# A change to a kernel

A Trainium2 kernel in Tile. Each change is traced through the code before it is run; then its result is given, and at the end why.

## The inputs

From the reference program:

~~~python
D_MODEL = 1024
BATCH = 1
SEQ = 256
DEPTH = 2
D_FF = 2816
CONV_K = 4
SSM_EXPAND = 2
SSM_INNER = SSM_EXPAND * D_MODEL
SSM_HEAD_DIM = 64
SSM_HEADS = SSM_INNER // SSM_HEAD_DIM
SSM_GROUPS = 4
SSM_STATE = 128
SSM_CONV_DIM = SSM_INNER + 2 * SSM_GROUPS * SSM_STATE
SSM_CHUNK = 128
DN_HEADS = 8
DN_HEAD_K = 128
DN_HEAD_V = 128
DN_K_DIM = DN_HEADS * DN_HEAD_K
DN_V_DIM = DN_HEADS * DN_HEAD_V
DN_CONV_DIM = 2 * DN_K_DIM + DN_V_DIM
DN_CHUNK = 64
IN_SPLIT_SIZES = (SSM_INNER, SSM_CONV_DIM, SSM_HEADS,
                  DN_CONV_DIM, DN_V_DIM, DN_HEADS, DN_HEADS,
                  D_MODEL, D_MODEL)
IN_DIM = sum(IN_SPLIT_SIZES)
EPS = 1e-6
kernel_name = "hybrid_ssd_gdn_macaron_trunk"
_drawn_inputs = setup_inputs
def setup_inputs(seed: int = 0) -> dict:
    key = jax.random.key(seed)
    k = jax.random.split(key, 23)
    f32 = jnp.float32
    def dense(kk, shape, fan_in):
        return jax.random.normal(kk, shape, f32) * fan_in ** -0.5
    def gain(kk, shape):
        return 1.0 + 0.02 * jax.random.normal(kk, shape, f32)
    def dt_bias(kk, shape):
        u = jax.random.uniform(kk, shape, f32)
        dt = jnp.exp(u * (math.log(0.1) - math.log(1e-3)) + math.log(1e-3))
        return dt + jnp.log(-jnp.expm1(-dt))
    def a_log(kk, shape):
        return jnp.log(jax.random.uniform(kk, shape, f32, 1.0, 16.0))
    L = DEPTH
    return {
        "x": jax.random.normal(k[0], (BATCH, SEQ, D_MODEL), f32),
        "ffn1_norm": gain(k[1], (L, D_MODEL)),
        "ffn1_w_in": dense(k[2], (L, D_MODEL, 2 * D_FF), D_MODEL),
        "ffn1_w_out": dense(k[3], (L, D_FF, D_MODEL), D_FF),
        "mix_norm": gain(k[4], (L, D_MODEL)),
        "w_in": dense(k[5], (L, D_MODEL, IN_DIM), D_MODEL),
        "ssm_conv_w": dense(k[6], (L, CONV_K, SSM_CONV_DIM), CONV_K),
        "ssm_conv_b": 0.02 * jax.random.normal(k[7], (L, SSM_CONV_DIM), f32),
        "ssm_dt_bias": dt_bias(k[8], (L, SSM_HEADS)),
        "ssm_a_log": a_log(k[9], (L, SSM_HEADS)),
        "ssm_d": 1.0 + 0.1 * jax.random.normal(k[10], (L, SSM_HEADS), f32),
        "ssm_norm": gain(k[11], (L, SSM_INNER)),
        "ssm_w_branch": dense(k[12], (L, SSM_INNER, D_MODEL), SSM_INNER),
        "dn_conv_w": dense(k[13], (L, CONV_K, DN_CONV_DIM), CONV_K),
        "dn_dt_bias": dt_bias(k[14], (L, DN_HEADS)),
        "dn_a_log": a_log(k[15], (L, DN_HEADS)),
        "dn_norm": gain(k[16], (L, DN_HEAD_V)),
        "dn_w_branch": dense(k[17], (L, DN_V_DIM, D_MODEL), DN_V_DIM),
        "w_out": dense(k[18], (L, D_MODEL, D_MODEL), D_MODEL),
        "ffn2_norm": gain(k[19], (L, D_MODEL)),
        "ffn2_w_in": dense(k[20], (L, D_MODEL, 2 * D_FF), D_MODEL),
        "ffn2_w_out": dense(k[21], (L, D_FF, D_MODEL), D_FF),
        "final_norm": gain(k[22], (D_MODEL,)),
    }
def setup_inputs(seed=0):
    import zlib
    import numpy as np
    out = dict(_drawn_inputs(seed))
    spreads = {}
    factors = {'ffn1_norm': 3.879,
     'ssm_conv_b': 2.948,
     'ssm_norm': 17.561,
     'dn_norm': 29.208,
     'ffn2_norm': 5.748,
     'final_norm': 7.957}
    for name, (base, spread) in spreads.items():
        noise = np.random.default_rng([zlib.crc32(name.encode()), seed]).standard_normal(out[name].shape)
        drawn = base * np.exp(spread * noise) if base else spread * noise
        out[name] = __import__('jax').numpy.asarray(drawn.astype(out[name].dtype))
    for name, factor in factors.items():
        out[name] = (out[name] * factor).astype(out[name].dtype)
    return out
~~~

## The kernel

This version passes the check below. Parts that the changes do not touch are left out, as marked.

~~~python
from contextlib import ExitStack
import concourse.bass as bass
import concourse.tile as tile
from concourse import mybir
from concourse._compat import with_exitstack
F32 = mybir.dt.float32
F32R = mybir.dt.float32r
I32 = mybir.dt.int32
AF = mybir.ActivationFunctionType
ALU = mybir.AluOpType
AX = mybir.AxisListType
PSUM = bass.MemoryType.PSUM
DRAM = bass.MemoryType.DRAM
P = 128
D = 1024
S = 256
DEPTH = 2
FF = 2816
EPS = 1e-6
KT = D // P
FC = FF // 256
GS = 4
LPW = 48 * 5 + 16 + 1
RPW = 112
CW = 7 * P
PRI = 400
NRAW = 5
NSPL = 5
START = 2
PLACES = 6 * [40]
TURN = (17, 19)
FFN = "f" + 8 * "c" + "A" + 4 * "c" + "A" + 4 * "c" + "A" + 2 * "c" + "A" + 2 * "c" + "BdBBBddddd"
PAIRS = [(1, 2), (3, 4), (5, 6), (7, 8)]
DIRECT = [0, 1, 18, 19, 20, 21]
ORDER = """
# ... lines 36 to 40 left out
def trunk_kernel(ctx, tc, x, wst, wsm, norms, lpar, rpar, cst, out):
    nc = tc.nc
    V, A, G, PE = nc.vector, nc.scalar, nc.gpsimd, nc.tensor
    cpool = ctx.enter_context(tc.tile_pool(name="cpool", bufs=1))
    wpool = ctx.enter_context(tc.tile_pool(name="wpool", bufs=1))
    slots = ctx.enter_context(tc.tile_pool(name="slots", bufs=1))
    s2 = ctx.enter_context(tc.tile_pool(name="s2", bufs=9))
    sm = ctx.enter_context(tc.tile_pool(name="sm", bufs=1))
    accp = ctx.enter_context(tc.tile_pool(name="accp", bufs=4, space=PSUM))
    trp = ctx.enter_context(tc.tile_pool(name="trp", bufs=4, space=PSUM))
    dram = ctx.enter_context(tc.tile_pool(name="dram", bufs=2, space=DRAM))
    def act(o, i, func=AF.Copy, **kw):
        return A.activation(out=o, in_=i, func=func, **kw)
    def tt(o, a, b, op):
        return V.tensor_tensor(out=o, in0=a, in1=b, op=op)
    def stt(o, a, s, b, op0, op1):
        return V.scalar_tensor_tensor(out=o, in0=a, scalar=s, in1=b, op0=op0, op1=op1)
    def ts(o, a, s1, op0, sc2=None, op1=None):
        if op1 is None:
            return V.tensor_scalar(out=o, in0=a, scalar1=s1, scalar2=None, op0=op0)
        return V.tensor_scalar(out=o, in0=a, scalar1=s1, scalar2=sc2, op0=op0, op1=op1)
    def f(ap):
        return ap.bitcast(F32)
    def tmp2(name):
        return s2.tile([P, 512], F32, tag="s2", name=name)
    def trb(name):
        return trp.tile([P, 512], F32, tag="tr", name=name)
    def accb(name):
        return accp.tile([P, 512], F32, tag="acc", name=name)
    def small(shape, name, bufs=2):
        return sm.tile(shape, F32, tag=name, name=name, bufs=bufs)
# ... lines 72 to 74 left out
    def plan_plain(j, n):
        for i in range(j, j + n):
            stream.append(("w", i))
            plan.append(("d", [len(stream) - 1], len(stream)))
        return j + n
# ... lines 80 to 117 left out
    n_forms = len(plan)
    state = {"loaded": 0, "prepped": 0, "taken": 0, "last": None, "hold": False, "behind": {}, "late": {}, "first": 0, "turns": {}, "first_chunk": False, "cap": n_forms}
    raws, halves = {}, {}
    def tile_of(i):
        return wst[i // 2, :, (i % 2) * 1024 :][:, 0:1024]
    def add_to(r, i):
        G.dma_start(out=r[:], in_=tile_of(i), accum_op=ALU.add)
    def load(j):
        kind, i = stream[j][:2]
# ... lines 127 to 129 left out
        if kind == "y":
            r = slots.tile([P, 1024], F32, tag=f"y{state['first']}", name="wsum")
            state["first"] = (state["first"] + 1) % 4
        else:
            r = wpool.tile([P, 1024], F32, tag="wraw", name="wraw", bufs=NRAW)
        with ExitStack() as behind:
            if kind != "w":
                behind.enter_context(tc.issue_after(state["last"].ins))
            state["last"] = nc.sync.dma_start(r[:], tile_of(i))
        raws[j] = r
    def prep(i):
        kind, js, _ = plan[i]
        hi = wpool.tile([P, 1024], F32R, tag="whi", name="whi", bufs=NSPL)
        lo = wpool.tile([P, 1024], F32R, tag="wlo", name="wlo", bufs=NSPL)
        r = raws[js[0]]
        with ExitStack() as behind:
# ... lines 146 to 148 left out
            if kind in ("q1", "q2"):
                to, by = (raws[k][:] for k in js[1:])
                tt(to, to, by, ALU.add)
            if i in state["late"]:
                behind.enter_context(tc.issue_after(state["late"].pop(i).ins))
            tt(lo[:], r[:], f(hi[:]), ALU.subtract)
        if kind == "q0":
            tt(r[:], r[:], raws[js[2]][:], ALU.add)
# ... lines 157 to 161 left out
    def ahead(key, n, fn):
        while state[key] < n:
            fn(state[key])
            state[key] += 1
    def take():
        j = state["taken"]
        state["taken"] = j + 1
        ahead("loaded", limit[min(j + NSPL, n_forms) - 1], load)
        ahead("prepped", min(j + 1 if state["hold"] else j + NSPL, n_forms, state["cap"]), prep)
        return halves.pop(j)
    def rsqrt(o, v, shape):
        state["pow"] = G.tensor_tensor(out=o, in0=v, in1=mhalf[:, 0:1].to_broadcast(shape), op=ALU.pow)
    def norm_vec(i):
        nw = cpool.tile([P, D], F32, tag="nw", name="nw")
        with tc.issue_after(state["last"].ins):
            nc.sync.dma_start(nw[:], norms[i].partition_broadcast(P))
        return [nw[:, n * 512 : (n + 1) * 512] for n in range(2)]
    h = cpool.tile([P, 2, D], F32, name="h")
    cs = cpool.tile([P, CW], F32, name="cs")
    row = slots.tile([1, D], F32, tag="y0", name="row")
    nc.scalar.dma_start(row[:], norms[0:1, :])
    nc.scalar.dma_start(cs[:, 0:P], cst[:, 0:P])
    for t in range(2):
        for n in range(2):
            nc.sync.dma_start(
                h[:, t, n * 512 : (n + 1) * 512], x[t * P : (t + 1) * P, n * 512 : (n + 1) * 512]
            )
    ahead("loaded", 4, load)
    nc.sync.dma_start(cs[:, P:CW], cst[:, P:CW])
    ident = cs[:, 0:P]
    U = cs[:, P : 2 * P]
    UU = cs[:, P : 3 * P]
    LIMN = cs[:, 3 * P : 3 * P + 64]
    LIMT = cs[:, 3 * P + 64 : 4 * P]
    SEL = [cs[:, 4 * P : 5 * P], cs[:, 5 * P : 6 * P]]
    LAST = cs[:, 6 * P : 7 * P]
    mhalf = cpool.tile([P, 1], F32, name="mhalf")
    V.memset(mhalf[:], -0.5)
    one = cpool.tile([1, P], F32, name="one")
# ... lines 201 to 204 left out
    Y = [cpool.tile([P, 512], F32, name=f"Y{i}") for i in range(2)]
    for y in Y:
        G.memset(y[:], 0.0)
    uW = cpool.tile([P, KT * 2 * S + 64], F32R, name="uW")
    uT = uTh = uTl = None
    places = list(PLACES)
    def place_input():
        nonlocal uT, uTh, uTl
        o = places.pop(0)
        uT = uW[:, o : o + KT * 2 * S].rearrange("p (k o t) -> p k o t", k=KT, o=2)
        uTh, uTl = uT[:, :, 0], uT[:, :, 1]
    def rstd_of(t):
        ss = small([P, 2], "ss")
        for n in range(2):
            junk = tmp2("junk")
            state["square"] = act(junk[:], h[:, t, n * 512 : (n + 1) * 512], AF.Square, scale=1.0 / 32.0, accum_out=ss[:, n : n + 1])
        z = small([P, 2], "zz")
        ts(z[:, 0:1], ss[:, 0:1], ss[:, 1:2], ALU.add, EPS, ALU.add)
        rsqrt(z[:, 1:2], z[:, 0:1], [P, 1])
        return z[:, 1:2]
    def rms_chain(t, nw):
        r = rstd_of(t)
        hns = []
        for n in range(2):
            hn = tmp2("hn")
            ins = stt(hn[:], h[:, t, n * 512 : (n + 1) * 512], r, nw[n], ALU.mult, ALU.mult)
            hns.append(hn)
        def turn(n):
            bank = trb("hnT")
            for k in range(4):
                PE.transpose(bank[:, k * P : (k + 1) * P], hns[n][:, k * P : (k + 1) * P], ident)
            oh = uTh[:, 4 * n : 4 * n + 4, t * P : (t + 1) * P]
            ol = uTl[:, 4 * n : 4 * n + 4, t * P : (t + 1) * P]
            bv = bank[:].rearrange("p (k t) -> p k t", k=4)
            return [act(oh, bv), tt(ol, bv, f(oh), ALU.subtract)]
        return ins, turn
    def norm_first(nw):
        place_input()
        with tc.high_priority(offset=PRI):
            _, turn0 = rms_chain(0, nw)
            ins, turn1 = rms_chain(1, nw)
            state["behind"][0], state["late"][0] = [state["square"].ins], ins
            ahead("prepped", 1, prep)
            with tc.issue_after(state["whi"].ins):
# ... lines 249 to 251 left out
        for i in range(1, 4):
            state["behind"][i] = [done[0].ins]
            state["late"][i] = done[1]
        state["turns"] = {8: (turn0, 1), 11: (turn1, 1)}
        state["first_chunk"] = True
    def norm_in(nw, add):
        place_input()
        for t in range(2):
# ... lines 260 to 273 left out
            else:
                state["behind"][n + 4] = (state["square"].ins, ins.ins)
                state["late"][n + 2] = added
                state["late"][n + 3] = ins
                state["turns"] = {i: (turn, n_) for n_, i in enumerate(TURN)}
                state["cap"] = n + 4
    def mm3(ps, lh, ll, rh, rl, start, stop):
        PE.matmul(ps, lh, rh, start=start, stop=False)
        PE.matmul(ps, lh, rl, start=False, stop=False)
        return PE.matmul(ps, ll, rh, start=False, stop=stop)
    def mm3w(ps, wh, wl, mh, ml, start, stop, cut=False):
        PE.matmul(ps, wh, mh, start=start, stop=False)
        if cut:
            PE.matmul(ps[:, :P], wh, ml[:, :P], start=False, stop=False)
            PE.matmul(ps[:, P:], wh, ml[:, P:], start=False, stop=False)
        else:
            PE.matmul(ps, wh, ml, start=False, stop=False)
        PE.matmul(ps, wl, mh, start=False, stop=stop)
    def tok_chunk(ps, ks):
# ... lines 293 to 298 left out
        for t, k0, (wh, wl) in order:
# ... lines 300 to 307 left out
            for j, (st, mv) in enumerate(three):
                ins = PE.matmul(ps[t][:], st, mv, start=k0 == 0 and j == 0, stop=k0 == KT - 2 and j == 5)
                if i in state["turns"]:
# ... lines 311 to 313 left out
                    if not state["turns"] and state["cap"] < n_forms:
                        state["late"][state["cap"]] = state["input"][1]
                        state["cap"] = n_forms
                i += 1
# ... lines 318 to 360 left out
    def residual(po, nw):
        def add(t):
            banks = [(po[t][n][:], n * 512) for n in range(2)]
            if nw is None and t == 1:
                banks.append((po[2][:, 0:256], 768))
            for bank, c0 in banks:
                hv = h[:, t, c0 : c0 + bank.shape[-1]]
                ins = stt(hv, bank, 0.5, hv, ALU.mult, ALU.add)
            return ins
        if nw is None:
            return add
        norm_in(nw, add)
    def close(po, stat, n_k, nw):
        out_chunks(po, stat, list(range(2)), n_k - 1, group=2)
        out_chunks(po, stat, list(range(2, n_k - NSPL)), n_k - 1)
        state["hold"] = True
        out_chunks(po, stat, list(range(n_k - NSPL, n_k)), n_k - 1, group=NSPL, split=nw is None)
        return residual(po, nw)
    def block_products(todo, begin, end):
        for bank, st, prs in todo:
            wh, wl = take()
            for i, p in enumerate(prs):
                sh, sl = st(p)
                c = slice(i * 512, (i + 1) * 512)
                mm3(bank[:], sh, sl, wh[:, c], wl[:, c], begin and i == 0, end and i == 1)
    def join(pb):
        hv = [[h[:, t, n * 512 : (n + 1) * 512] for n in range(2)] for t in range(2)]
        half, u2, u4, u3, u5 = (tmp2(n) for n in ("half", "u2", "u4", "u3", "u5"))
        def onto(o, u):
            G.dma_start(out=o, in_=u[:], accum_op=ALU.add)
        act(half[:], pb[1][:], scale=0.5)
        onto(hv[0][0], half)
        stt(u2[:], pb[6][:], 0.5, half[:], ALU.mult, ALU.add)
        stt(u4[:], pb[5][:], 0.5, u2[:], ALU.mult, ALU.subtract)
        onto(hv[0][1], u4)
        yield
        stt(u3[:], pb[7][:], 0.5, u2[:], ALU.mult, ALU.add)
        onto(hv[1][0], u3)
        stt(u5[:], pb[5][:], 0.5, u3[:], ALU.mult, ALU.subtract)
        onto(hv[1][1], u5)
        yield
# ... lines 402 to 423 left out
    def ffn(nxt):
        gh = [slots.tile([P, 8, S], F32R, tag=t_, name="gh") for t_ in ("sA", "sB", "sC")]
        gl = [slots.tile([P, 8, S], F32R, tag=t_, name="gl") for t_ in ("sD", "sE", "sF")]
        bsa = slots.tile([P, 2, 2, 3, P], F32R, tag="sG", name="bsa")
        bsb = slots.tile([P, 16, P], F32R, tag="sH", name="bsb")
        bsc = slots.tile([P, 4, 2, P], F32R, tag="sI", name="bsc")
        bsd = s2.tile([P, 2, 2, P], F32R, tag="s2", name="bsd")
        bsb3 = bsb[:, 0:12].rearrange("p (i o j) t -> p i o j t", i=2, o=2)
        bsb1 = bsb[:, 12:16].rearrange("p (i o) t -> p i o t", i=2)
        def sums(p, j):
            q, i = (p - 1) // 2, (p - 1) % 2
            if j < 3:
                b = (bsa[:], bsb3)[q % 2]
                return b[:, i, 0, j, :], b[:, i, 1, j, :]
            b = (bsc[:, 0:2], bsc[:, 2:4], bsb1, bsd[:])[q]
            return b[:, i, 0, :], b[:, i, 1, :]
        def block_sums(p, g2):
            sf = tmp2("sf")
            a11, a21, a12, a22 = (g2[:, j * P : (j + 1) * P] for j in range(4))
            s1, s2_, s3, s4 = (sf[:, j * P : (j + 1) * P] for j in range(4))
            tt(s1, a21, a22, ALU.subtract)
            tt(s3, a11, a21, ALU.subtract)
            tt(s2_, s1, a11, ALU.subtract)
            tt(s4, a12, s2_, ALU.add)
            q, i = (p - 1) // 2, (p - 1) % 2
# ... lines 449 to 452 left out
            act(h1, s4)
            tt(l3, s3v, f(h3), ALU.subtract)
            tt(l1, s4, f(h1), ALU.subtract)
        def split(k0, bv):
            oh = gh[k0 // 8][:, k0 % 8 : k0 % 8 + 2, :]
            ol = gl[k0 // 8][:, k0 % 8 : k0 % 8 + 2, :]
            act(oh, bv)
            tt(ol, bv, f(oh), ALU.subtract)
        def stat(k, t):
            return (gh[k // 8][:, k % 8, t * P : (t + 1) * P], gl[k // 8][:, k % 8, t * P : (t + 1) * P])
# ... lines 463 to 471 left out
        for c in range(FC - 1):
            g2 = tmp2("g2")
            for a in range(2):
                ps = accb("fc")
                chan_chunk(ps, cut or (c, a) == (1, 0))
                cut = False
                sg = s2.tile([P, S], F32, tag="ca", name="sg", bufs=2)
                act(sg[:], ps[:, 0:S], AF.Silu)
                tt(g2[:, a * S : (a + 1) * S], sg[:], ps[:, S : 2 * S], ALU.mult)
                todo = todo[1:]
                if c == 0 and a == 0:
                    bank = trb("gT")
                    for k in range(2):
                        for t in range(2):
                            PE.transpose(bank[:, k * S + t * P : k * S + (t + 1) * P], gt[t][:, k * P : (k + 1) * P], ident)
                    split(0, bank[:].rearrange("p (k t) -> p k t", k=2))
            split(2 * c + 2, g2[:].rearrange("p (k t) -> p k t", k=2))
            if c + 1 <= PAIRS[-1][-1]:
                block_sums(c + 1, g2)
            if todo[0] == "A":
                if not pb:
                    pb.update({i: trb(f"p{i}") for i in (1, 6, 5, 7)})
                four = [
                    (pb[1], lambda p: stat(2 * p, 0), PAIRS[n]),
                    (pb[5], lambda p: sums(p, 0), PAIRS[n]),
                    (pb[7], lambda p: sums(p, 2), PAIRS[n]),
                    (pb[6], lambda p: sums(p, 1), PAIRS[n]),
                ]
                block_products(four, n == 0, n == len(PAIRS) - 1)
                todo, cut = todo[1:], True
                n += 1
        po = [[accb("o"), accb("o")] for _ in range(2)]
        return close_blocks(po, stat, sums, pb, nxt)
    def mixer(l, nxt):
        with tc.issue_after(state["last"].ins):
            wsr = slots.tile([P, KT, 48], F32, tag="y3", name="wsr")
            nc.sync.dma_start(wsr[:], wsm[l])
            rp = cpool.tile([P, RPW], F32, tag="rp", name="rp")
            nc.sync.dma_start(rp[:], rpar[l].partition_broadcast(P))
            lp = cpool.tile([P, LPW], F32, tag="lp", name="lp")
            nc.sync.dma_start(lp[:], lpar[l])
        nxt = norm_vec(nxt)
        snw = lp[:, 240:256]
        dnw = lp[:, 256:257]
        alog = rp[:, 40:80]
        dsk = rp[:, 80:112]
        yz = {}
        open_ = {}
        def tok_unit(key, part, done):
            if part != 1:
                open_[key] = [accb("t0"), accb("t1")]
            tok_chunk(open_[key], range(KT) if part is None else range(4 * part, 4 * part + 4))
            if part != 0:
                for t in range(2):
                    done(t, open_[key][t])
        def z_unit(g, part):
            if part != 1:
                yz[g] = slots.tile([P, 2, 512], F32, tag=f"y{g}", name="yz")
            tok_unit(("z", g), part, lambda t, ps: act(yz[g][:, t, :], ps[:], AF.Silu))
        def conv(ps, ti, dest, bias):
            cp = lp[:, 5 * ti : 5 * ti + 5]
            ca = s2.tile([P, S], F32, tag="ca", name="ca", bufs=2)
            if bias:
                act(ca[:], ps, AF.Identity, scale=cp[:, 3:4], bias=cp[:, 4:5])
            else:
                act(ca[:], ps, AF.Copy, scale=cp[:, 3:4])
            for j in range(1, 4):
                stt(ca[:, j:], ps[:, : S - j], cp[:, 3 - j : 4 - j], ca[:, j:], ALU.mult, ALU.add)
            act(dest, ca[:].rearrange("p (c i) -> p c i", c=4), AF.Silu)
        z_unit(0, None)
        wsc = cpool.tile([P, KT, 2, 48], F32R, tag="wsc", name="wsc")
        with tc.issue_after(state["input"][0].ins), tc.issue_after(state["input"][1].ins):
            act(wsc[:, :, 0], wsr[:])
            tt(wsc[:, :, 1], wsr[:], f(wsc[:, :, 0]), ALU.subtract)
        la = small([P, 2, 40], "la", 1)
        sp = small([P, 2, 40], "sp", 1)
        ac = small([P, 2, 40], "ac", 1)
        dq = small([P, 2, 16], "dq", 1)
        pq = small([P, 2, 4, 4], "pq", 1)
        rows = sm.tile([40, 2, P], F32, tag="rows", name="rows", bufs=1)
        rdram = dram.tile([40, S], F32, tag="rdram", name="rdram")
        gbt = []
        def scalars():
            psm = trb("psm")
            for kt in range(KT):
                both = wsc[:, kt].rearrange("p o c -> p (o c)")
                if kt < KT - 1:
                    PE.matmul(psm[0:96, 0:S], both, uTh[:, kt, :], start=kt == 0, stop=False)
                PE.matmul(psm[0:48, 0:S], wsc[:, kt, 0], uTl[:, kt, :], start=False, stop=False)
                if kt == KT - 1:
                    PE.matmul(psm[0:96, 0:S], both, uTh[:, kt, :], start=False, stop=True)
            smT = s2.tile([96, S], F32, tag="s2", name="smT")
            act(smT[:], psm[0:96, 0:S])
            pst = trb("pst")
            for t in range(2):
                PE.transpose(pst[:, t * 96 : (t + 1) * 96], smT[:, t * P : (t + 1) * P], ident[0:96, 0:96])
            pv2 = pst[:, 0:192].rearrange("p (t o c) -> p t o c", t=2, o=2)
            pvs = small([P, 2, 48], "pvs", 1)
            pv = pvs[:]
            act(pv, pv2[:, :, 1])
            tt(pv, pv2[:, :, 0], pv, ALU.add)
            scr = s2.tile([P, 5, 2, 40], F32, tag="s2", name="scr")
            xb, ax, z, s_, q_ = (scr[:, i] for i in range(5))
            tt(xb, pv[:, :, 0:40], rp[:, None, 0:40].to_broadcast([P, 2, 40]), ALU.add)
            act(dq[:, :, 8:16], pv[:, :, 40:48], AF.Tanh, scale=0.5)
            ts(dq[:, :, 8:16], dq[:, :, 8:16], 0.5, ALU.mult, 0.5, ALU.add)
            ea = small([P, 40], "ea", 1)
            stt(ax, xb, -1.0, xb, ALU.mult, ALU.max)
            with tc.issue_after(act(z, ax, AF.Exp, scale=-1.0).ins):
                act(ea[:], alog, AF.Exp)
            ts(s_, z, 2.0, ALU.add)
            V.reciprocal(out=s_, in_=s_)
            tt(s_, s_, z, ALU.mult)
            tt(q_, s_, s_, ALU.mult)
            ts(z, q_, 1.0 / 15.0, ALU.mult)
            for d_ in (13.0, 11.0, 9.0, 7.0, 5.0, 3.0):
                stt(z, z, 1.0 / d_, q_, ALU.add, ALU.mult)
            stt(z, z, 1.0, s_, ALU.add, ALU.mult)
            ts(ax, xb, 0.0, ALU.max)
            stt(sp[:], z, 2.0, ax, ALU.mult, ALU.add)
            stt(la[:], sp[:], -1.0, ea[:, None, :].to_broadcast([P, 2, 40]), ALU.mult, ALU.mult)
            yield
            psr = trb("psr")
            for t in range(2):
                PE.matmul(psr[0:40, t * 256 : (t + 1) * 256], la[:, t, :], UU, start=True, stop=True)
            pr = psr[:].rearrange("p (t c) -> p t c", t=2)
            V.tensor_copy(rows[0:32], pr[0:32, :, 0:P])
            V.tensor_copy(rows[32:40], pr[32:40, :, P : 2 * P])
            nc.sync.dma_start(rdram[:], rows[:].rearrange("p t c -> p (t c)"))
            pac = trb("pac")
            for t in range(2):
                PE.transpose(pac[:, t * 40 : (t + 1) * 40], rows[:, t, :], ident[0:40, 0:40])
            V.tensor_copy(ac[:], pac[:, 0:80].rearrange("p (t c) -> p t c", t=2))
            V.tensor_copy(dq[:, :, 0:8], ac[:, :, 32:40])
            yield
            psp = trb("psp")
            for c in range(4):
                PE.matmul(psp[:, c * 16 : (c + 1) * 16], SEL[c % 2], dq[:, c // 2, :], start=True, stop=True)
            for a in range(2):
                V.tensor_copy(
                    pq[64 * a : 64 * a + 64].rearrange("p k h c -> p c k h"),
                    psp[64 * a : 64 * a + 64, 0:64].rearrange("p (c k h a) -> p c k h a", c=4, k=2, h=4)[:, :, :, :, a],
                )
        Gp = pq[:, 0]
        Bp = pq[:, 1]
        kP = slots.tile([P, 4, 4, 2, 64], F32, tag="sA", name="kP")
        qP = slots.tile([P, 4, 4, 2, 64], F32, tag="sB", name="qP")
        Q = slots.tile([P, 16, P], F32, tag="sC", name="Q")
        AT = slots.tile([P, 16, P], F32, tag="sD", name="AT")
        T = slots.tile([P, 16, P], F32, tag="sE", name="T")
        TT = slots.tile([P, 16, P], F32, tag="sF", name="TT")
        with tc.issue_after(state["pow"].ins):
            for z in (Q, AT, T, TT):
                G.memset(z[:], 0.0)
        dT = slots.tile([P, 16, 64], F32, tag="sI", name="dT")
        dN = slots.tile([P, 16, 64], F32, tag="y3", name="dN")
        kd = slots.tile([P, 3, 4, P], F32, tag="sG", name="kd")
        vb = slots.tile([P, 4, 4, P], F32, tag="sH", name="vb")
        eA = small([P, 32], "eA", 1)
        dE = small([P, 32], "dE", 1)
        egl = small([P, 8, 4], "egl", 1)
        eG = small([P, 4, 4], "eG", 1)
        c2 = small([P, 4, 4], "c2", 1)
        c3n = small([P, 4, 4], "c3n", 1)
        kq = small([P, 4, 4], "kq", 1)
        oe = small([P, 4, 4], "oe", 1)
        def masks():
            for hp in range(4):
                gb = s2.tile([P, 2, 4, 64], F32, tag="s2", name="gb")
                nc.sync.dma_start(
                    gb[:].rearrange("p a c i -> p (a c i)"),
                    rdram[32 + 2 * hp : 34 + 2 * hp].rearrange("a b -> (a b)").partition_broadcast(P),
                )
                gbt.append(gb)
            for hp in range(4):
                hc = slice(4 * hp, 4 * hp + 4)
                for a in range(2):
                    rows_ = slice(64 * a, 64 * a + 64)
                    tt(
                        dT[rows_, hc], gbt[hp][rows_, a],
                        Gp[rows_, hp, :, None].to_broadcast([64, 4, 64]), ALU.subtract,
                    )
                    V.tensor_copy(egl[:, 2 * hp + a, :], gbt[hp][:, a, :, 63])
            for p0 in (0, 8):
                pr = slice(p0, p0 + 8)
                tt(dN[:, pr], dT[:, pr], LIMN[:, None, :].to_broadcast([P, 8, 64]), ALU.max)
                tt(dT[:, pr], dT[:, pr], LIMT[:, None, :].to_broadcast([P, 8, 64]), ALU.min)
                act(dN[:, pr], dN[:, pr], AF.Exp, scale=-1.0)
                act(dT[:, pr], dT[:, pr], AF.Exp)
            act(egl[:], egl[:], AF.Exp)
            lb = trb("lb")
            PE.matmul(lb[:, 0:32], LAST, ac[:, 0, 0:32], start=True, stop=True)
            tt(dE[:], lb[:, 0:32], ac[:, 0, 0:32], ALU.subtract)
            act(dE[:], dE[:], AF.Exp)
            act(eA[:], ac[:, 1, 0:32], AF.Exp)
            act(eG[:], Gp, AF.Exp)
        def turned(src, hp):
            bank = trb("turned")
            for c in range(4):
                PE.transpose(bank[:, c * P : (c + 1) * P], src[:, hp, c].rearrange("p a i -> p (a i)"), ident)
            nb = small([P, 4], "nb")
            junk = tmp2("x2")
            for c in range(4):
                sl = slice(c * P, (c + 1) * P)
                act(junk[:, sl], bank[:, sl], AF.Square, accum_out=nb[:, c : c + 1])
            return bank, nb
        def own(bank, x, y, hp):
            for c in range(4):
                for a in range(2):
                    PE.matmul(
                        bank[64 * a : 64 * a + 64, c * 64 : (c + 1) * 64], x[:, hp, c, a, :], y[:, hp, c, a, :],
                        start=True, stop=True,
                    )
        qev = {}
        def k_unit(hp):
# ... lines 687 to 690 left out
            def rest():
                ktb, nb = turned(kP, hp)
                ts(kq[:, hp], nb[:], EPS, ALU.add)
                c1 = small([P, 4], "c1")
                V.reciprocal(out=c1[:], in_=kq[:, hp])
                tt(c1[:], c1[:], Bp[:, hp], ALU.mult)
                stt(c3n[:, hp], c1[:], -1.0, eG[:, hp], ALU.mult, ALU.mult)
                kkb = trb("kkb")
                own(kkb, kP, kP, hp)
                kk = s2.tile([P, 4, 64], F32, tag="s2", name="kk")
# ... lines 701 to 711 left out
        def q_unit(hp):
# ... lines 713 to 716 left out
            def rest():
                _, nb = turned(qP, hp)
                ts(oe[:, hp], nb[:], EPS, ALU.add, EPS * 128.0, ALU.mult)
                qkb = trb("qkb")
                own(qkb, kP, qP, hp)
                for a in range(2):
                    rows_ = slice(64 * a, 64 * a + 64)
                    qk = qkb[rows_, 0:256].rearrange("p (c i) -> p c i", c=4)
                    tt(AT[rows_, 4 * hp : 4 * hp + 4, rows_], dT[rows_, 4 * hp : 4 * hp + 4], qk, ALU.mult)
                yield
            return rest()
        def v_unit(hp):
            ps = accb("vv")
            chan_chunk(ps, hp == 2)
            vP = s2.tile([P, 4, 2, 64], F32, tag="s2", name="vP")
            for a in range(2):
                conv(ps[:, a * S : (a + 1) * S], 16 + 2 * hp + a, vP[:, :, a, :], False)
            def rest():
                vtb = trb("vtb")
                for c in range(4):
                    PE.transpose(vtb[:, c * P : (c + 1) * P], vP[:, c].rearrange("p a i -> p (a i)"), ident)
                for c in range(4):
                    act(vb[:, c, hp, :], vtb[:, c * P : (c + 1) * P], scale=c2[:, hp, c : c + 1])
                yield
            return rest()
        def invert():
            dq1 = dram.tile([P, 16, 16], F32, tag="dq1", name="dq1")
            dq2 = dram.tile([P, 2, 16, 16], F32, tag="dq2", name="dq2")
            for b in range(8):
                r0 = 16 * b
                nc.sync.dma_start(dq1[r0 : r0 + 16].rearrange("pr r s -> r pr s"), Q[r0 : r0 + 16, :, r0 : r0 + 16])
            X = s2.tile([P, 16, 16], F32, tag="s2", name="X")
            X2 = s2.tile([P, 2, 16, 16], F32, tag="s2", name="X2")
            with tc.issue_after(qev["ins"].ins):
                V.memset(X2[:], 0.0)
                V.memset(X2[:].rearrange("p a r s -> p (a r s)")[:, 0:256:17], 1.0)
            nc.sync.dma_start(X[:], dq1[:])
            yield
            Tl = X2[:, 0]
            tp = small([P, 64], "tp", 1)
            for c in range(15):
                n, m = 15 - c, c + 1
                t_ = tp[:, : n * m].rearrange("p (a b) -> p a b", a=n)
                tt(t_, X[:, c + 1 :, c : c + 1].to_broadcast([P, n, m]), Tl[:, c : c + 1, 0:m].to_broadcast([P, n, m]), ALU.mult)
                tt(Tl[:, c + 1 :, 0:m], Tl[:, c + 1 :, 0:m], t_, ALU.subtract)
            V.tensor_copy(X2[:, 1].rearrange("p r s -> p s r"), X2[:, 0])
            nc.sync.dma_start(dq2[:], X2[:])
            for b in range(8):
                r0 = 16 * b
                nc.sync.dma_start(T[r0 : r0 + 16, :, r0 : r0 + 16], dq2[r0 : r0 + 16, 0].rearrange("pr r s -> r pr s"))
                nc.sync.dma_start(TT[r0 : r0 + 16, :, r0 : r0 + 16], dq2[r0 : r0 + 16, 1].rearrange("pr r s -> r pr s"))
            yield
            def half_mm(bank, i, lhsT, rhs, w=64):
                for r in (0, 64):
                    PE.matmul(bank[r : r + 64, i * w : (i + 1) * w], lhsT[:, r : r + 64], rhs, start=True, stop=True)
# ... lines 772 to 800 left out
            for half in range(2):
# ... lines 802 to 818 left out
                yield
        so4 = small([P, 4, 4], "so4", 1)
        def recur():
            St = slots.tile([P, 2, 4, P], F32, tag="sI", name="St")
            for c in range(4):
                if c > 0:
# ... lines 825 to 835 left out
                    for hp in range(4):
                        stt(
                            rh[:, hp * P : (hp + 1) * P], ksb[:, hp * P : (hp + 1) * P], c3n[:, hp, c : c + 1],
                            vb[:, c, hp, :], ALU.mult, ALU.add,
# ... lines 840 to 851 left out
                yield
                if c < 3:
                    sbk = [trb("sb0"), trb("sb1")]
                    for hp in range(4):
                        for a in range(2):
                            PE.matmul(
                                sbk[a][:, hp * P : (hp + 1) * P],
                                kd[64 * a : 64 * a + 64, c, hp, :], vn[64 * a : 64 * a + 64, hp * P : (hp + 1) * P],
                                start=True, stop=True,
                            )
                    for a in range(2):
                        if c == 0:
                            act(St[:, a].rearrange("p h d -> p (h d)"), sbk[a][:])
                        else:
                            for hp in range(4):
                                sv = sbk[a][:, hp * P : (hp + 1) * P]
                                stt(St[:, a, hp, :], St[:, a, hp, :], egl[:, 2 * hp + a, c : c + 1], sv, ALU.mult, ALU.add)
                ob = trb("ob")
                for hp in range(4):
                    PE.matmul(ob[:, hp * P : (hp + 1) * P], AT[:, 4 * hp + c, :], vn[:, hp * P : (hp + 1) * P], start=True, stop=True)
                ov = vb[:, c].rearrange("p h d -> p (h d)")
                if c > 0:
                    tt(ov, ob[:], os_[:], ALU.add)
                else:
                    act(ov, ob[:])
                o2 = tmp2("o2")
                act(o2[:], ov, AF.Square)
                so = small([P, 4], "so")
                V.tensor_reduce(out=so[:], in_=o2[:].rearrange("p (h d) -> p h d", h=4), axis=AX.X, op=ALU.add)
                stt(so[:], so[:], 1.0 / 128.0, oe[:, :, c], ALU.mult, ALU.add)
                rsqrt(so4[:, c], so[:], [P, 4])
                yield
                tt(vb[:, c], vb[:, c], so4[:, c, :, None].to_broadcast([P, 4, P]), ALU.mult)
        def drain(g):
            for _ in g:
                pass
        def zd_unit(hp):
            ps = accb("zd")
            chan_chunk(ps)
            act(late["zdT"][:, 2 * hp : 2 * hp + 2, :].rearrange("p h t -> p (h t)"), ps[:], AF.Silu)
        def bc_unit(i, dst):
            ps = accb("bc")
            chan_chunk(ps)
            for a in range(2):
                conv(ps[:, a * S : (a + 1) * S], 24 + 2 * i + a, dst[:, 2 * i + a].rearrange("p (c i) -> p c i", c=4), True)
        late = {}
        def bcm(i):
            if "BC" not in late:
                late["BC"] = slots.tile([P, 8, S], F32, tag="sC", name="BC")
            bc_unit(i, late["BC"])
        def zdm(i):
            if "zdT" not in late:
                late["zdT"] = slots.tile([P, 8, S], F32, tag="sE", name="zdT")
            zd_unit(i)
        def ssd_pre():
            BT, CT = late["BC"][:, 0:4], late["BC"][:, 4:8]
            cbt = slots.tile([P, 3 * GS, P], F32, tag="sF", name="cbt")
            late["cbx"] = cbx = cbt[:, 2 * GS :]
            late["cbm"] = cbm = cbt[:, : 2 * GS].rearrange("p (g t) l -> p g t l", g=GS)
            for g in range(GS):
                cbb = trb("cbb")
                PE.matmul(cbb[:, 0 : 2 * P], BT[:, g, 0:P], CT[:, g, :], start=True, stop=True)
                PE.matmul(cbb[:, 2 * P : 3 * P], BT[:, g, P : 2 * P], CT[:, g, P : 2 * P], start=True, stop=True)
                tt(
                    cbm[:, g],
                    cbb[:].rearrange("p (t o l) -> p t o l", t=2, o=2)[:, :, 0, :],
                    U[:, None, :].to_broadcast([P, 2, P]),
                    ALU.mult,
                )
                act(cbx[:, g], cbb[:, P : 2 * P])
            yield
        xsT = {}
        decs = {}
        def decay(g):
            dc = slots.tile([P, 8, 2, P], F32, tag=("sA", "sB")[g % 2], name="dc")
            nc.sync.dma_start(
                dc[:].rearrange("p h t l -> p (h t l)"),
                rdram[8 * g : 8 * g + 8].rearrange("a b -> (a b)").partition_broadcast(P),
            )
            tt(
                dc[:], dc[:],
                ac[:, :, 8 * g : 8 * g + 8].rearrange("p t h -> p h t")[:, :, :, None].to_broadcast([P, 8, 2, P]),
                ALU.subtract,
            )
            dv = dc[:].rearrange("p h t l -> p (h t l)")
            ts(dv, dv, 0.0, ALU.min)
            act(dv, dv, AF.Exp)
            tt(dc[:], dc[:], late["cbm"][:, g, None].to_broadcast([P, 8, 2, P]), ALU.mult)
            decs[g] = dc
        def xs_unit(g, i):
            if i == 0:
                xsT[g] = slots.tile([P, 4, S], F32, tag=("sG", "sI")[g % 2], name="xsT")
            ps = accb("xs")
            chan_chunk(ps, (g, i) == (2, 0))
            for a in range(2):
                conv(
                    ps[:, a * S : (a + 1) * S], 32 + 4 * g + 2 * i + a,
                    xsT[g][:, 2 * i + a].rearrange("p (c i) -> p c i", c=4), True,
                )
        def ssd(g):
            dc = decs[g]
            hs = slice(8 * g, 8 * g + 8)
            def bc8(ap):
                return ap[:, :, None].to_broadcast([P, 8, 64])
            def v8(ap):
                return ap.rearrange("p (h d) -> p h d", h=8)
            xd, xt = [], []
            for t in range(2):
                xb_ = trb("xsb")
                for k in range(4):
                    PE.transpose(xb_[:, k * P : (k + 1) * P], xsT[g][:, k, t * P : (t + 1) * P], ident)
                d1 = tmp2("xD")
                d2 = tmp2("xdt")
                tt(v8(d1[:]), v8(xb_[:]), bc8(dsk[:, hs]), ALU.mult)
                tt(v8(d2[:]), v8(xb_[:]), bc8(sp[:, t, hs]), ALU.mult)
                xd.append(d1)
                xt.append(d2)
            xe = tmp2("xe")
            tt(v8(xe[:]), v8(xt[0][:]), bc8(dE[:, hs]), ALU.mult)
            yield
            for t in range(2):
                yb = trb("ydb")
                for hh in range(8):
                    for r in (0, 64):
                        PE.matmul(
                            yb[r : r + 64, hh * 64 : (hh + 1) * 64], dc[:, hh, t, r : r + 64],
                            xt[t][:, hh * 64 : (hh + 1) * 64], start=True, stop=True,
                        )
                tt(xd[t][:], xd[t][:], yb[:], ALU.add)
            yob = trb("yob")
            PE.matmul(yob[:], late["cbx"][:, g, :], xe[:], start=True, stop=True)
            yo = tmp2("yo")
            tt(v8(yo[:]), v8(yob[:]), bc8(eA[:, hs]), ALU.mult)
            tt(xd[1][:], xd[1][:], yo[:], ALU.add)
            ss = small([P, 2], "sss")
            for t in range(2):
                yv = yz[g][:, t, :]
                tt(yv, yv, xd[t][:], ALU.mult)
                jk = tmp2("jk")
                act(jk[:], yv, AF.Square, accum_out=ss[:, t : t + 1])
            ts(ss[:], ss[:], 1.0 / 512.0, ALU.mult, EPS, ALU.add)
            rr = small([P, 2], "srr")
            rsqrt(rr[:], ss[:], [P, 2])
            for t in range(2):
                yv = yz[g][:, t, :]
                act(yv, yv, scale=rr[:, t : t + 1])
            yield
        tg = {}
        def gate(s_, n, part):
            if s_ not in tg:
                tg[s_] = slots.tile([P, 2, D], F32, tag=("sA", "sD")[s_], name="tg")
            v = tg[s_][:, :, n * 512 : (n + 1) * 512]
            tok_unit(("g", s_, n), part, lambda t, ps: act(v[:, t, :], ps[:], AF.Tanh, scale=0.5))
        brT = {}
        def dn_T(hp):
            bank = trb("oT")
            bv = bank[:].rearrange("p (a c i) -> p a c i", a=2, c=4)
            for c in range(4):
                PE.transpose(bv[:, :, c, :], vb[:, c, hp, :], ident)
            og = tmp2("og")
            stt(og[:], bank[:], dnw, late["zdT"][:, 2 * hp : 2 * hp + 2, :].rearrange("p h t -> p (h t)"), ALU.mult, ALU.mult)
            oh = s2.tile([P, 2, S], F32R, tag="s2", name="bh")
            ol = s2.tile([P, 2, S], F32R, tag="s2", name="bl")
            act(oh[:].rearrange("p a t -> p (a t)"), og[:])
            tt(ol[:].rearrange("p a t -> p (a t)"), og[:], f(oh[:]).rearrange("p a t -> p (a t)"), ALU.subtract)
            brT[("d", hp)] = (oh, ol)
        def ss_T(j):
# ... lines 1019 to 1024 left out
            oh = s2.tile([P, 2, S], F32R, tag="s2", name="bh")
            ol = s2.tile([P, 2, S], F32R, tag="s2", name="bl")
            for k in range(2):
                w = snw[:, 2 * j + k : 2 * j + k + 1]
                act(oh[:, k], bank[:, k * S : (k + 1) * S], scale=w)
                stt(ol[:, k], bank[:, k * S : (k + 1) * S], w, f(oh[:, k]), ALU.mult, ALU.subtract)
            brT[("s", j)] = (oh, ol)
        def branch(kind, n, mk, tail=1):
            ps = [[accb("b"), accb("b")] for _ in range(2)]
            held = {}
            def stat(k, t):
                oh, ol = held[k // 2]
                return oh[:, k % 2, t * P : (t + 1) * P], ol[:, k % 2, t * P : (t + 1) * P]
            made = 1
            for j0 in list(range(n - tail)) + [n - tail]:
                js = range(j0, j0 + (tail if j0 == n - tail else 1))
                while made < min(js[-1] + 2, n):
                    mk(made)
                    made += 1
# ... lines 1044 to 1047 left out
        def dn_branch():
            ps = branch("d", 4, dn_T)
            m = tg[1]
            for t in range(2):
                for n in range(2):
                    sl = slice(n * 512, (n + 1) * 512)
                    stt(m[:, t, sl], m[:, t, sl], 1.0, ps[t][n][:], ALU.add, ALU.mult)
        sc, inv, rc = scalars(), invert(), recur()
        units = {"k": k_unit, "q": q_unit, "v": v_unit}
# ... lines 1057 to 1101 left out
        mh = slots.tile([P, KT, S], F32R, tag="sE", name="mh")
        ml = slots.tile([P, KT, S], F32R, tag="sH", name="ml")
        def merge(t):
            for n in range(2):
                sl = slice(n * 512, (n + 1) * 512)
                mt = tmp2("mt")
                stt(mt[:], tg[0][:, t, sl], 1.0, ps[t][n][:], ALU.add, ALU.mult)
                tt(m[:, t, sl], m[:, t, sl], mt[:], ALU.add)
                bank = trb("mT")
# ... lines 1111 to 1115 left out
                act(oh, bv)
                tt(ol, bv, f(oh), ALU.subtract)
        for t in range(2):
            with tc.high_priority(offset=PRI):
                merge(t)
        po = [[accb("o"), accb("o")] for _ in range(2)]
        def stat(k, t):
            return mh[:, k, t * P : (t + 1) * P], ml[:, k, t * P : (t + 1) * P]
# ... lines 1124 to 1128 left out
        add = ffn(norm_vec(3 * l + 3) if l + 1 < DEPTH else None)
    nw = norm_vec(3 * DEPTH)
    for t in range(2):
        add(t)
        cuts = ((0, 512), (512, 1024)) if t == 0 else ((0, 512), (512, 768), (768, 1024))
        ss = small([P, 4], "ssf", 1) if t else small([P, 2], "ss")
        o = tmp2("fo"), tmp2("fo")
        for i, (c0, c1) in enumerate(cuts):
# ... lines 1137 to 1140 left out
            if i == 1 and t:
                tt(ss[:, 3:4], ss[:, 0:1], ss[:, 1:2], ALU.add)
        z = small([P, 2], "zz")
        ts(z[:, 0:1], ss[:, i : i + 1], ss[:, 3:4] if t else ss[:, 0:1], ALU.add, EPS, ALU.add)
        rsqrt(z[:, 1:2], z[:, 0:1], [P, 1])
        ts(o[0][:], o[0][:], z[:, 1:2], ALU.mult)
        act(o[1][:], o[1][:], scale=z[:, 1:2])
        nc.sync.dma_start(out[t * P : (t + 1) * P, 0:512], o[0][:])
        (nc.scalar if t else nc.sync).dma_start(out[t * P : (t + 1) * P, 512:1024], o[1][:])
def _layout(inp):
    import numpy as np
    f32 = np.float32
    def cols(w):
        n = w.shape[1] // 512
        a = w.reshape(2, 4, P, n, 512)
        return a.transpose(3, 0, 2, 1, 4).reshape(2 * n, P, 2048)
    def chans(w):
        n = w.shape[1] // 256
        return w.reshape(8, P, n, 256).transpose(2, 1, 0, 3).reshape(n, P, 2048)
    def rows(w):
        n = w.shape[0] // 256
        return w.reshape(n, 2, P, 1024).transpose(0, 2, 1, 3).reshape(n, P, 2048)
    def blocks(w):
        a = w.reshape(2 * FC, P, 2, 512)
        out, direct, prs = [], list(DIRECT), list(PAIRS)
        for kind in FFN:
            if kind == "d":
                out.append(a[direct.pop(0)].reshape(P, 1024))
            elif kind == "A":
                two = prs.pop(0)
                for r, c in ((0, 0), (0, 1), (1, 1), (1, 0)):
                    out.append(np.concatenate([a[2 * p + r, :, c] for p in two], axis=1))
        return np.stack(out).reshape(FC, 2, P, 1024).transpose(0, 2, 1, 3).reshape(FC, P, 2048)
    wst, wsm, lpar, rpar, norms = [], [], [], [], []
    for l in range(DEPTH):
        def ffn(wi, wo):
            gate, up = wi[:, :FF], wi[:, FF:]
            wst.append(cols(np.concatenate([gate[:, :256], up[:, :256]], axis=1)))
            both = np.stack([gate[:, 256:].reshape(D, -1, P), up[:, 256:].reshape(D, -1, P)], axis=2)
            wst.append(chans(both.reshape(D, -1)))
            wst.append(blocks(wo))
# ... lines 1182 to 1203 left out
        cw = np.zeros((48, P, 5), f32)
        dc = inp["dn_conv_w"][l]
        sc = inp["ssm_conv_w"][l]
        sb = inp["ssm_conv_b"][l]
        order = [(dc, 1024, 8, None), (dc, 0, 8, None), (dc, 2048, 8, None), (sc, 2048, 8, sb), (sc, 0, 16, sb)]
        i = 0
        for cwt, c0, n, bias in order:
            for j in range(n):
                sl = slice(c0 + j * P, c0 + (j + 1) * P)
                cw[i, :, :4] = cwt[:, sl].T
                if bias is not None:
                    cw[i, :, 4] = bias[sl]
                i += 1
        lpar.append(
# ... lines 1218 to 1230 left out
    U = (i[:, None] <= i[None, :]).astype(f32)
# ... lines 1232 to 1248 left out
def kernel(**inputs):
# ... lines 1250 to 1255 left out
    for name in ("x", "wst", "wsm", "norms", "lpar", "rpar", "cst"):
        a = np.ascontiguousarray(laid[name])
        arrays[f"in_{name}_dram"] = a
        args.append(nc.dram_tensor(f"in_{name}_dram", a.shape, mybir.dt.from_np(a.dtype), kind="ExternalInput").ap())
    args.append(nc.dram_tensor("out_dram", (S, D), F32, kind="ExternalOutput").ap())
# ... lines 1261 to 1265 left out
~~~

## The check

Each version is built for the chip and then run in the instruction-level simulator with its race detector on. The run must end, and the outputs must be finite and agree with the reference within bounds. A version can fail by a data race, a semaphore race, a deadlock, NaN or inf, wrong values, a read of memory that it has not written, or a refusal by the build. The simulator fills memory that was never written with NaN and refuses most reads of bytes that still belong to an earlier tile. Tile gives a tile its slot at its first write; tiles of one tag take their slots in the order in which the code first writes them, while other ready work may be reordered; a deadlock over slots is found when the kernel is built. The race detector takes semaphore waits and drains, with what follows from them, as order. Queue order serves between TensorE's matmuls and transposes, except in the row-tile case below; on another engine it does not order a compute instruction's write after an earlier compute instruction's read, whatever the distance. It also counts as data races, when nothing orders them, two engines on one PSUM bank and 32-partition quadrant, reads included; two matmuls from different row tiles of one tiling mode into one bank and quadrant; and two Pool instructions in which different Q7 cores both read or both write the same 16 partitions, the cores being counted from each operand's start partition. A wait on an engine's compute instruction covers its earlier compute instructions. Most reads of SBUF or PSUM bytes last written under another tensor's name are refused, padding included.

## Change 1, to the kernel above

~~~diff
--- before.py
+++ after.py
@@ -546,6 +546,7 @@
         la = small([P, 2, 40], "la", 1)
         sp = small([P, 2, 40], "sp", 1)
         ac = small([P, 2, 40], "ac", 1)
+        nac = small([P, 2, 40], "nac", 1)
         dq = small([P, 2, 16], "dq", 1)
         pq = small([P, 2, 4, 4], "pq", 1)
         rows = sm.tile([40, 2, P], F32, tag="rows", name="rows", bufs=1)
@@ -603,6 +604,7 @@
                 PE.transpose(pac[:, t * 40 : (t + 1) * 40], rows[:, t, :], ident[0:40, 0:40])
             V.tensor_copy(ac[:], pac[:, 0:80].rearrange("p (t c) -> p t c", t=2))
             V.tensor_copy(dq[:, :, 0:8], ac[:, :, 32:40])
+            ts(nac[:], ac[:], -1.0, ALU.mult)
             yield
             psp = trb("psp")
             for c in range(4):
@@ -928,15 +930,11 @@
                 dc[:].rearrange("p h t l -> p (h t l)"),
                 rdram[8 * g : 8 * g + 8].rearrange("a b -> (a b)").partition_broadcast(P),
             )
-            tt(
-                dc[:], dc[:],
-                ac[:, :, 8 * g : 8 * g + 8].rearrange("p t h -> p h t")[:, :, :, None].to_broadcast([P, 8, 2, P]),
-                ALU.subtract,
-            )
-            dv = dc[:].rearrange("p h t l -> p (h t l)")
-            ts(dv, dv, 0.0, ALU.min)
-            act(dv, dv, AF.Exp)
-            tt(dc[:], dc[:], late["cbm"][:, g, None].to_broadcast([P, 8, 2, P]), ALU.mult)
+            for hh in range(8):
+                for t in range(2):
+                    dv = dc[:, hh, t, :]
+                    act(dv, dv, AF.Exp, bias=nac[:, t, 8 * g + hh : 8 * g + hh + 1])
+            stt(dc[:], dc[:], 1.0, late["cbm"][:, g, None].to_broadcast([P, 8, 2, P]), ALU.min, ALU.mult)
             decs[g] = dc
         def xs_unit(g, i):
             if i == 0:
~~~

### Trace

1. The diff, in order.
   - A new tile `nac`, `[P, 2, 40]` fp32, pool `sm`, its own tag, one buffer: 320 bytes per partition.
   - In `scalars()`, `ts(nac[:], ac[:], -1.0, ALU.mult)` is added after the copies into `ac` and `dq`.
   - In `decay(g)`, the VectorE subtract, the VectorE `min` with 0, one large Exp and the product with `cbm` become 16 ScalarE Exps with bias `nac[...]`, then one `stt` doing `min` with 1.0 and the product. The buffer is still `dc` `[P, 8, 2, P]`, tag sA or sB. No PSUM bank or semaphore is named.

2. Space, in bytes per partition, from the printed tiles with small ones padded to 32.
   - `s2`: 9·2048 + 2·1024 = 20480.
   - `slots`: sA to sF 49152, sG 6144, sH 8192, sI 4096, y0 to y3 16384, together 83968.
   - `wpool`: 5·4096 + 10·4096 = 61440.
   - `cpool`: h 8192, cs 3584, mhalf 32, one 512, Y 4096, uW 16640, nw 4096, wsc 3072, rp 448, lp 1056, together 41728.
   - `sm`: la, sp and ac 960, dq and pq 256, rows 1024, pvs 384, ea 160, tp 256, eA/dE/egl 384, eG to oe 320, so4 64, nb/c1/so 192, ss/zz/sss/srr 256, ssf 32, together 4288.
   
   The printed total is 211904; with `nac` it is 212224. The Trainium skill's SBUF page gives about 208 KiB usable, about 212,800 bytes, so about 600 remain. Lines 201 to 204 and other left-out lines might allocate more; on the printed lines it fits.

3. Who writes `nac` before `decay` reads it? The only write covers all 80 columns, right after `V.tensor_copy(ac[:], ...)` and in the same stretch of `scalars()`, before its second `yield`. The old `decay` needed `ac` from that stretch too. Tile sees VectorE write `ac`, VectorE read it and write `nac`, then ScalarE read `nac`, and generates the waits. `nac` is never rewritten within a layer. In layer 1 its single slot is taken again after the old tile's readers release it, as with `ac`. No race is left here.

4. Are the new operands legal? The bias `nac[:, t, 8*g+hh : 8*g+hh+1]` is `[P, 1]` fp32 in SBUF, a form the ScalarE page of the Trainium skill allows. Column for g=0, hh=0 is 0; for g=1, hh=3 it is 11; for g=3, hh=7 it is 31, inside the 40. Input and output are `dc[:, hh, t, :]`, 128 contiguous elements, written exactly in place. The `stt` takes `dc[:]` and the same broadcast of `cbm` that the removed product took. Its free dims reduce to 8 × 256, with step 0 on the 8 for `cbm`. Both start at partition 0. Legal.

5. Does the loop cover the whole tile? hh 0..7 times t 0..1 gives 16 runs of 128, all 2048 columns of `dc`. First trip: hh=0, t=0, columns 0..127. A middle trip: hh=4, t=0, columns 1024..1151. Last: hh=7, t=1, columns 1920..2047. The broadcast DMA writes all 2048 beforehand. Sign: ACTIVATE gives exp(1·row + (−ac)), which is the old row − ac inside the exponential.

6. Is moving the clamp past Exp the same value? In exact arithmetic min(exp(d), 1) = exp(min(d, 0)). The question is the range of d where it is positive. `stt(la[:], sp[:], -1.0, ea...)` makes la negative, and the product with `UU` makes its running sum, decreasing along 128 tokens. `dc[p, hh, t, l]` minus `ac[p, t, ...]` is therefore positive for l < p. That is the half `U` later masks, and at p=127, l=0 it is the sum of 127 values |la|.

7. How large does that get? `a_log` is the log of a uniform draw from 1 to 16, so `ea` reaches nearly 16. `dt_bias` is the inverse softplus of a dt log-uniform from 0.001 to 0.1, and the projected part has a spread near 1 (unit-RMS input, `mix_norm` not scaled up, weights scaled by fan-in). Softplus then averages roughly 1.5 times dt. For dt = 0.08 and A = 12, |la| is about 1.5 per token, about 180 over a chunk. The fp32 exponential overflows above about 88.7. That needs dt·A above roughly 0.45, which about an eighth of draws meet: some four of 32 heads per layer, and two layers. No head anywhere crossing it is very unlikely.

8. What does the overflow do? The old line `ts(dv, dv, 0.0, ALU.min)` kept every Exp input at or below 0. Now Exp writes +inf into the lower part of `dc` for such heads. The later `stt` gives min(inf, 1) = 1, times `cbm`, which is 0 there through `U`, so 0. No NaN arises and final numbers would agree. The inf nevertheless stands in SBUF as an instruction's output, and is read by the `stt`. The check lists NaN or inf as a failure, and the forecast choice counts one on the way. Whether it inspects every intermediate is not settled by the code.

9. Remaining place: 16 short Exps instead of one per group share the in-order ScalarE queue. They need no new slot, and `dc` is held over the same span, so no slot cycle is added.

10. Weighing: sync, shapes, coverage and printed space close. The one fault is the Exp before the clamp, which overflows to inf on these inputs almost certainly. The outputs would be right if only they were examined, so the doubt lies there. The forecast is that the run stops on inf from an Exp in `decay`.

Verdict before the run: it produces NaN or inf (chance of passing: 32 in 100).

### Result

The version produced NaN or inf.

~~~text
NonfiniteError: dt.float32@dc_5197_set+1792:[[2048, 128], [1, 128]]_acted has 195 nonfinite elements, 1.190185546875%
~~~

## Trying a fix

Steps 7 and 8 found this fault. Offset 1792 is 7·256, so the Exp on `dc[:, 7, 0, :]` overflowed; 195 of its 128·128 elements are the 1.19 percent. The clamp must act before Exp: min(row − ac, 0) equals min(row, ac) − ac.

~~~diff
--- before.py
+++ after.py
@@ -931,4 +931,9 @@
                 rdram[8 * g : 8 * g + 8].rearrange("a b -> (a b)").partition_broadcast(P),
             )
+            tt(
+                dc[:], dc[:],
+                ac[:, :, 8 * g : 8 * g + 8].rearrange("p t h -> p h t")[:, :, :, None].to_broadcast([P, 8, 2, P]),
+                ALU.min,
+            )
             for hh in range(8):
                 for t in range(2):
~~~

With `dc` at most `ac`, adding `nac` gives at most 0, and exactly 0 where the clamp acts, so no Exp can overflow. The operands are those of the removed subtract, and no tile or slot is added. Bias, 16 Exps and the fused product stay. What remains is a fault hidden behind the stop: left-out allocations against the remaining bytes are already excluded, since the build passed. The risk is small. Chance of passing: 94 in 100.

The patched version passed the check.

The run confirms that the overflow is gone and the outputs agree; the patched version was not run on a chip. The patch cures the fault. It gives up part of the change: one VectorE pass over `dc` returns, a `min` with `ac` in place of the old subtract and clamp. The bias, the 16 Exps and the fused product stay. The `min` with 1.0 in `stt` can now only trim an Exp result rounded above 1.

## Why change 1 failed

The message and the code together give the rule that decides the case: the check refuses inf or NaN in what an Exp itself writes, even where a later instruction masks it. Before the change `ts(dv, dv, 0.0, ALU.min)` ahead of the Exp protected these lines.

On a chip (not run) the code's arithmetic gives min(inf, 1) = 1, times a `cbm` that `U` makes 0 there. Only the checker should object.

The trace in hindsight. The forecast was right, and steps 6 to 8 decided it. Recounted: 211904 + 320 = 212224 bytes, about 600 under about 212,800; a threshold of dt·A near 0.466 gives about 12% of draws, some four of 32 heads. Step 7's 1.5 factor is an estimate. Step 2 left lines 201 to 204 open; the build ran, so space sufficed. The doubt in step 8 is settled: the simulator inspects an intermediate Exp output. The message stopped that run, so whether the final outputs of the failing version would agree is not shown; those of the patched version do.

To carry over. When a clamp is moved from before an Exp to after it, bound the Exp's input over the whole tile, masked half included, because this check refuses an inf in an intermediate even if a later min and a zero mask remove it.
